# A change to a kernel

A Trainium2 kernel in raw Bass. Each change is traced through the code before it is run; then its result is given, and at the end why.

## The inputs

From the reference program:

~~~python
D_MODEL = 1024
BATCH = 1
SEQ = 128
DEPTH = 2
DEC_BATCH = 1
DEC_SEQ = 512
PAST_LEN = 128
GRID_W = 64
ATT_HEADS = 8
ATT_QK_DIM = 64
ATT_V_DIM = 2 * ATT_QK_DIM
ATT_QK_WIDTH = ATT_HEADS * 2 * ATT_QK_DIM
ATT_WIDTH = ATT_HEADS * ATT_V_DIM
ROPE_BASE = 10000.0
ROPE_AXIS_DIM = ATT_QK_DIM // 2
Q_BLOCK = 128
CONV_WIDTH = D_MODEL
CONV_K = 3
REC_HEADS = 8
REC_DK = 128
REC_DV = D_MODEL // REC_HEADS
REC_KW = REC_HEADS * REC_DK
REC_WIDTH = REC_HEADS * REC_DV
REC_CHUNK = 32
N_BRANCH = 3
PEER_HEADS = 8
PEER_N_KEYS = 128
PEER_N_EXPERTS = PEER_N_KEYS * PEER_N_KEYS
PEER_KEY_DIM = 256
PEER_HALF = PEER_KEY_DIM // 2
PEER_TOPK = 16
PEER_BLOCK = 128
LN_EPS = 1e-5
DEEPNORM_ALPHA = (2 * DEPTH) ** 0.25
DEEPNORM_BETA = (8 * DEPTH) ** -0.25
IN_SIZES = (ATT_QK_WIDTH, ATT_QK_WIDTH, ATT_WIDTH,
            CONV_WIDTH, CONV_WIDTH, CONV_WIDTH,
            REC_KW, REC_KW, REC_KW, REC_WIDTH, REC_WIDTH,
            N_BRANCH * D_MODEL)
W_IN_COLS = sum(IN_SIZES)
~~~

The reference program's inputs, by name, type and shape:

~~~text
x_prompt: float32 [1, 128, 1024]
x_sample: float32 [1, 512, 1024]
c: float32 [1, 1024]
cache_attn_k: float32 [1, 2, 128, 8, 128]
cache_attn_v: float32 [1, 2, 128, 8, 128]
state_hgrn: float32 [1, 2, 2, 8, 128, 128]
c_ctx: float32 [1024]
mod_w: float32 [2, 1024, 6144]
mod_b: float32 [2, 6144]
w_in: float32 [2, 1024, 14336]
attn_lambda: float32 [2, 4, 64]
attn_subln: float32 [2, 128]
conv_w: float32 [2, 3, 1024]
conv_b: float32 [2, 1024]
rec_lb: float32 [2, 2, 1024]
rec_norm: float32 [2, 128]
w_branch: float32 [2, 3, 1024, 1024]
w_out: float32 [2, 1024, 1024]
ln_g: float32 [2, 2, 1024]
ln_b: float32 [2, 2, 1024]
peer_wq: float32 [2, 1024, 2048]
peer_keys: float32 [2, 8, 2, 128, 128]
peer_u: float32 [2, 16384, 1024]
peer_v: float32 [2, 16384, 1024]
~~~

## The kernel

This version passes the check below. Parts that the changes do not touch are left out, as marked.

~~~python
import itertools
import math
from contextlib import ExitStack, contextmanager
import numpy as np
import concourse.bass as bass
from concourse import mybir
F32 = mybir.dt.float32
F32R = mybir.dt.float32r
U32 = mybir.dt.uint32
ALU = mybir.AluOpType
ACT = mybir.ActivationFunctionType
AX = mybir.AxisListType
P = 128
D = 1024
KT = D // P
DEPTH = 2
# ... lines 17 to 19 left out
NB = TOK // P
# ... lines 21 to 26 left out
EXPERTS = 128 * 128
PH = 8
TOPK = 16
EPS = 1e-5
ALPHA = (2 * DEPTH) ** 0.25
LOWEST = -3.0e38
# ... lines 33 to 38 left out
def fresh(name):
    return f"{name}_{next(COUNT)}"
class Steps:
    def __init__(self, eng, sem, base=0):
        self.eng, self.sem, self.base, self.n = eng, sem, base, 0
    def mark(self, ins):
        self.n += 1
        ins.then_inc(self.sem, 1)
        return self.base + self.n
    def __call__(self, ins):
        self.eng.wait_ge(self.sem, self.mark(ins))
# ... lines 50 to 63 left out
        self.engine, self.evac, self.after_on, self.after, self.after_all = engine, evac, after_on, after, after_all
# ... lines 65 to 67 left out
        self.rows, self.out_split, self.column, self.ident = rows, out_split, column, ident
# ... lines 69 to 95 left out
def projections(nc, name, jobs, ring, beside=None, then=None):
# ... lines 97 to 266 left out
def mod_bias(T, l, i, n=1):
    return T["mod_b"][l, i:i + n].rearrange("a i p n -> p (a i) n")
def mod_store(eng, T, l, i, pieces, stored, n=1):
    rows = T["mod_rows"][l, :, CHUNK * i:CHUNK * (i + n)].rearrange("a q (i g n) -> g (a q) i n", g=MOD_GROUPS, n=P)
# ... lines 271 to 280 left out
    high, low = h_split
    with ExitStack() as ctx:
        def sb(name, shape, dt=F32):
            return ctx.enter_context(nc.sbuf_tensor(fresh(name), shape, dt))
        lb_in, rows = sb("lb_in", [2, DEPTH, D]), sb("lb_out", [2, DEPTH, 2, D])
        top, total, sel = sb("lb_top", [2, 1, D]), sb("lb_total", [2, D]), sb("lb_sel", [2, DEPTH])
# ... lines 287 to 289 left out
        flat = [t[:].rearrange("p k t -> p (k t)") for t in (main, room[0], room[1])]
# ... lines 291 to 388 left out
def merge_jobs(nc, l, T, branch, h_split, branch_split, sig, merged_t, merged_split=None):
# ... lines 390 to 429 left out
        out_split = [ctx.enter_context(nc.sbuf_tensor(fresh(f"conv_out_{part}"), [P, KT, TOK], F32R)) for part in ("high", "low")]
# ... lines 431 to 471 left out
        def sb(name, shape):
            return ctx.enter_context(nc.sbuf_tensor(fresh(name), shape, F32))
        self.nc, self.T, self.one = nc, T, bass.ds(l, 1)
        self.cos, self.sin, self.turned = o_tok[:, 0, 0:LAT], o_tok[:, 0, LAT:2 * LAT], o_tok[:, 1, 0:LAT]
# ... lines 476 to 480 left out
        T, tables, lam = self.T, self.S[0], self.S[1]
# ... lines 482 to 499 left out
        V = self.nc.vector
# ... lines 501 to 509 left out
        def sb(name, shape):
            return ctx.enter_context(nc.sbuf_tensor(fresh(name), shape, F32))
# ... lines 512 to 534 left out
        def sb(name, shape):
            return ctx.enter_context(nc.sbuf_tensor(fresh(name), shape, F32))
# ... lines 537 to 541 left out
        ps_s = ctx.enter_context(nc.psum_tensor(fresh("att_ps_s"), [P, 2, 1024], F32))
# ... lines 543 to 547 left out
        def where(n):
            return n // BLOCKS, n % BLOCKS
# ... lines 550 to 611 left out
                def turn(n):
                    pe.wait_ge(mixed, n + 1)
                    if n:
                        pe.wait_ge(pt_ready, n)
                    for kb in range(width(n) // P):
                        last = nc.tensor.transpose(ps_t[:, kb * P:(kb + 1) * P], prob[n % 2][:, 0, kb * P:(kb + 1) * P], ident[:])
                    last.then_inc(transposed, 1)
# ... lines 619 to 703 left out
        def sb(n, shape):
            return ctx.enter_context(nc.sbuf_tensor(fresh(f"{name}_{n}"), shape, F32))
# ... lines 706 to 716 left out
        V, ms_done, root_done = self.nc.vector, self.S[1], self.S[2]
# ... lines 718 to 741 left out
        def sb(name, shape, dt=F32):
            return ctx.enter_context(nc.sbuf_tensor(fresh(f"scan{d}_{name}"), shape, dt))
# ... lines 744 to 750 left out
        self.nc, self.T, self.d, self.lb, self.rows, self.kk, self.head = nc, T, d, lb, rows, kk, head
# ... lines 752 to 754 left out
        T, d, head = self.T, self.d, self.head
# ... lines 756 to 825 left out
def recurrent_out(nc, l, T, h_split, o_tok, sig, merged_t, ring, ident):
    with ExitStack() as ctx:
        branch_split = [ctx.enter_context(nc.sbuf_tensor(fresh(f"rec_out_{part}"), [P, KT, TOK], F32R)) for part in ("high", "low")]
# ... lines 829 to 835 left out
        def times_gate(c):
            def after(step, m, half):
                for j in range(2):
                    h = 4 * c + 2 * half + j
                    at = slice(h * P, (h + 1) * P)
                    last = nc.vector.scalar_tensor_tensor(o_tok[:, m, at], o_tok[:, m, at], beside.rstd[:, m * HEADS + h:m * HEADS + h + 1],
# ... lines 842 to 847 left out
        turn = Turn(o_tok, branch_split, beside.column[:, 0:1], ident)
# ... lines 849 to 852 left out
        self.gate, self.gate_rows, self.turn = gate, gate_rows, turn
        self.residual, self.x_rows, self.products = residual, x_rows, products
# ... lines 855 to 882 left out
def attention_out(nc, l, T, h_split, o_tok, sig, merged_t, x_tok, norm, rows, ring, ident):
    with ExitStack() as ctx:
        branch_split = [ctx.enter_context(nc.sbuf_tensor(fresh(f"att_out_{part}"), [P, KT, TOK], F32R)) for part in ("high", "low")]
# ... lines 886 to 889 left out
        turn = Turn(o_tok, branch_split, beside.column[:, 0:1], ident)
# ... lines 891 to 923 left out
def scan(nc, l, T, d, q_t, i_tok, kk, o_tok, ring, ident, then, head):
# ... lines 925 to 928 left out
    SUB, COMPS = 32, 6
    CW = COMPS * SUB
    XW = LEVELS + 1
    LAST = LEVELS * P
    PAIRS, GP, BLOCK_PAIRS = UNITS // 2, G // 2, HEADS // 2
    OFF = 512
# ... lines 935 to 937 left out
    with ExitStack() as ctx:
        def sb(name, shape, dt=F32):
            return ctx.enter_context(nc.sbuf_tensor(fresh(f"scan{d}_{name}"), shape, dt))
# ... lines 941 to 943 left out
        sides = [r[:].rearrange("p k n -> p (k n)") for r in ring]
# ... lines 945 to 948 left out
        part, summed = sb("part", [P, 2 * CW]), sb("summed", [P, 2, SUB])
# ... lines 950 to 957 left out
        def where(n):
            return blocks[n // HEADS], n % HEADS
# ... lines 960 to 977 left out
        with stage(nc, "sc_in", "sc_gate", "sc_ln", "sc_high", "sc_low", "sc_span", "sc_exped", "sc_turned", "sc_kdec",
# ... lines 979 to 997 left out
            def _(pe):
                def turn(g):
                    x = turn_item(g)
                    ps = ps_d[x % 2]
                    if g:
                        pe.wait_ge(low_done, g)
                        pe.wait_ge(rest_ready, g)
                    if x >= 2:
                        pe.wait_ge(exped, x - 1)
                    for m, lfp in enumerate((lf_high, lf_low)):
                        nc.tensor.matmul(ps[:, 0:W], suffix[:], lfp[g % 2][:], start=m == 0, stop=m == 1)
                    for h in range(G):
                        last = nc.tensor.transpose(ps[:, 512 + h * P:512 + (h + 1) * P], cols(group(kk, g), h), ident[:])
                    last.then_inc(spans, 1)
# ... lines 1012 to 1026 left out
                def pairs(q):
# ... lines 1028 to 1031 left out
                    for j in range(2):
# ... lines 1033 to 1037 left out
                        def far(t, width, a, s):
                            at = OFF + j * P + t * SUB
# ... lines 1040 to 1105 left out
            def _(act):
# ... lines 1107 to 1120 left out
                def side(g, first, last):
# ... lines 1122 to 1154 left out
            def _(dve):
                step = Steps(dve, dve_steps)
                V = nc.vector
                def low(g):
                    dve.wait_ge(high_done, g)
                    low_part(nc, lf_low[g % 2][:], lf[:], lf_high[g % 2][:]).then_inc(low_done, 1)
# ... lines 1161 to 1165 left out
                def side_of(q):
                    at = q % GP * 2 * XW * P
# ... lines 1168 to 1174 left out
                def assemble(q):
# ... lines 1176 to 1179 left out
                    full = [P, 2, P // SUB, SUB]
# ... lines 1181 to 1184 left out
                def carry(q):
                    b, at = heads(q)
# ... lines 1187 to 1198 left out
                    for j in range(2):
                        mine = state[:, at.start + j * P:at.start + (j + 1) * P]
                        last = V.scalar_tensor_tensor(mine, mine, decay[:, q % 4 * 2 + j:q % 4 * 2 + j + 1], s[:, j * P:(j + 1) * P], ALU.mult, ALU.add)
# ... lines 1202 to 1208 left out
                for q in range(PAIRS):
# ... lines 1210 to 1214 left out
                    if q % GP == 0 and g + 2 < GROUPS:
                        low(g + 2)
                    assemble(q)
# ... lines 1218 to 1230 stand in the diff
            piece = small[i][:, used[i]:used[i] + size]
            used[i] += size
            return piece if len(shape) == 1 else piece.rearrange("p (a n) -> p a n", a=shape[0])
# ... lines 1234 to 1237 left out
        diag = [carve(1, P) for _ in range(DIAGS)]
        lists, cand = carve(1, 2, P), carve(1, TOPK * TOPK)
        hit = carve(1, 2, TOPK * TOPK).rearrange("p a (i j) -> p a i j", i=TOPK)
        w_high, w_low = ([sb(f"ex_{n}{j}", [P, KT, HALF], F32R) for j in range(2)] for n in ("wh", "wl"))
        index = [sb(f"ex_index{j}", [P, TOPK], U32) for j in range(4)]
        centred = [sb(f"ex_centred{j}", [P, TOPK]) for j in range(4)]
        dot = [sb(f"ex_dot{j}", [P, TOPK]) for j in range(2)]
# ... lines 1245 to 1250 stand in the diff
        best, pos = sb("ex_best", [P, TOPK]), sb("ex_pos", [P, TOPK], U32)
        part_u, part_f = sb("ex_partu", [P, 2, TOPK], U32), sb("ex_partf", [P, 2, TOPK])
        num = sb("ex_num", [P, 2, TOPK])
        iota, base = sb("ex_iota", [P, TOPK]), sb("ex_base", [P, DEPTH])
# ... lines 1255 to 1260 left out
        goes_on = w_next is not None
        FIRST, POOL_BLOCKS = (PH - 1) * NB, (2, 3)
        ps_y = [ctx.enter_context(nc.psum_tensor(fresh(f"ex_ps_y{j}"), [P, D], F32)) for j in range(2)]
        ps_q = ctx.enter_context(nc.psum_tensor(fresh("ex_ps_q"), [P, 2, 2 * P], F32))
        ps_s = ctx.enter_context(nc.psum_tensor(fresh("ex_ps_s"), [P, 512], F32))
        ps_h = ctx.enter_context(nc.psum_tensor(fresh("ex_ps_h"), [P, D], F32))
        LEAD = 3
        def where(n):
            return n // NB, n % NB
        def query_job(n):
# ... lines 1271 to 1282 stand in the diff
            new_psum = [ps_h, ps_y[(units - 2) % 2]]
            @block.sync
            def _(sp):
                def weights(h):
                    sp.wait_ge(low_done, h)
                    sp.dma_start(raw, query_weights(T, l, h)).then_inc(raw_in, 16)
                sp.dma_start(iota[:], T["iota"]).then_inc(loaded, 16)
                sp.dma_start(base[:], T["base"]).then_inc(loaded, 16)
# ... lines 1291 to 1301 left out
                def residual_in(b):
# ... lines 1303 to 1305 left out
                    sp.dma_start(x_tok[:, b, :], middle(b)).then_inc(x_in, 16)
                for b in range(3):
                    residual_in(b)
                sp.wait_ge(scored, units)
                sp.dma_start(g_first, T["ln_g"][bass.ds(l, 1), 0, :].to_broadcast([P, D])).then_inc(first_gb, 16)
                sp.wait_ge(routed, units)
                sp.dma_start(b_first, T["ln_b"][bass.ds(l, 1), 0, :].to_broadcast([P, D])).then_inc(first_gb, 16)
                for j, row in enumerate(("ln_g", "ln_b")):
                    sp.dma_start(gb[:, j, :], T[row][bass.ds(l, 1), 1, :].to_broadcast([P, D])).then_inc(gb_in, 16)
# ... lines 1315 to 1323 stand in the diff
                for b in range(NB):
                    sp.wait_ge(x_done, b + 1)
                    sp.dma_start(x_to(b), x_tok[:, b, :]).then_inc(stored, 16)
# ... lines 1327 to 1352 stand in the diff
                for b in POOL_BLOCKS if goes_on else ():
                    x, h = x_tok[:, b, :], h_new[:, b, :]
                    pool.wait_ge(x_done, b + 1)
                    tail(nc.gpsimd.tensor_tensor(h, x, vec[:, 0, 1, :], ALU.mult))
                    nc.gpsimd.tensor_tensor(h, h, vec[:, 0, 0, :], ALU.add).then_inc(h_by_pool, 1)
# ... lines 1358 to 1403 stand in the diff
                head = Steps(dve, head_steps)
                def centre(b):
                    V.tensor_scalar(n_tok[:, b, :], r_tok[:, b, :], mv[:, b, 0:1], root[:, b:b + 1], ALU.subtract, ALU.mult).then_inc(n_done, 1)
# ... lines 1407 to 1411 left out
                def head_low_of(b):
                    cols = slice(b * P, (b + 1) * P)
                    dve.wait_ge(h_high, b + 1)
                    low_part(nc, h_split[1][:, :, cols], head_psum[b % 2][:].rearrange("p (k t) -> p k t", k=KT), h_split[0][:, :, cols]).then_inc(h_low, 1)
                def gather_sum(n):
                    h, b = where(n)
                    dve.wait_ge(v_used, TOPK * (n + 1))
                    if n == 0:
                        dve.wait_ge(kept, 16 * NB)
                    if h == 0:
                        V.tensor_copy(y_tok[:, b, :], ps_y[n % 2][:]).then_inc(y_out, 1)
                    else:
                        V.tensor_tensor(y_tok[:, b, :], y_tok[:, b, :], ps_y[n % 2][:], ALU.add).then_inc(y_out, 1)
# ... lines 1425 to 1432 left out
                def residual(b):
                    x, y = x_tok[:, b, :], y_tok[:, b, :]
                    if b == 0:
                        dve.wait_ge(gate_in, 32)
                    dve.wait_ge(y_out, FIRST + b + 1)
                    tail(V.tensor_tensor(y, y, gate[:, b // (NB - 1), :], ALU.mult))
                    tail(V.scalar_tensor_tensor(x, x, ALPHA, y, ALU.mult, ALU.add))
                    for half in range(2):
                        tail(V.bn_stats(stats[:, b, 6 * half:6 * half + 6], x_tok[:, b, half * 512:(half + 1) * 512]))
                    tail(V.bn_aggr(mv[:, b, :], stats[:, b, :]))
                    V.tensor_scalar(mv[:, b, 1:2], mv[:, b, 1:2], EPS, None, ALU.add).then_inc(var_done, 1)
                def inverse(part, b0, b1):
                    dve.wait_ge(root_done, part + 1)
                    tail(V.reciprocal(root[:, b0:b1], root[:, b0:b1]))
                def normal_rows(b):
                    x = x_tok[:, b, :]
                    if b == 0:
                        dve.wait_ge(gb_in, 32)
                    tail(V.scalar_tensor_tensor(x, x, mv[:, b, 0:1], gb[:, 0, :], ALU.subtract, ALU.mult))
                    V.scalar_tensor_tensor(x, x, root[:, b:b + 1], gb[:, 1, :], ALU.mult, ALU.add).then_inc(x_done, 1)
                def modulated(b):
# ... lines 1454 to 1457 left out
                def behind_dot(n, s):
                    if n == units - 2:
                        if s in (5, 7):
                            again((s - 5) // 2)
                        if s in (9, 12):
                            residual(s // 3 - 3)
                    if n == units - 1:
                        if s == 1:
                            again(2)
                        if s == 3:
                            residual(2)
                        if s == 8:
                            again(3)
                        if s == 12:
                            again(4)
                        if s == 13:
                            inverse(0, 0, 3)
                            normal_rows(0)
                        if s == 14:
                            normal_rows(1)
                def new_low_of(b):
                    cols = slice(b * P, (b + 1) * P)
                    dve.wait_ge(new_high, b + 1)
                    low_part(nc, h_split[1][:, :, cols], new_psum[b % 2][:].rearrange("p (k t) -> p k t", k=KT), h_split[0][:, :, cols]).then_inc(new_low, 1)
                dve.wait_ge(head_root, 1)
# ... lines 1483 to 1489 left out
                head_low_of(1)
                centre(3)
                centre(4)
# ... lines 1493 to 1530 stand in the diff
                onward(modulated, 1)
                gather_sum(units - 2)
                residual(3)
                onward(new_low_of, 0)
                onward(new_low_of, 1)
                inverse(1, 3, 4)
                normal_rows(3)
                gather_sum(units - 1)
                residual(4)
                onward(new_low_of, 2)
                onward(new_low_of, 3)
                inverse(2, 4, 5)
                normal_rows(4)
                onward(modulated, 4)
                onward(new_low_of, 4)
            @block.scalar
            def _(act):
                def high(h):
                    if h:
                        act.wait_ge(raw_in, 16 * h)
                    if h >= 2:
                        act.wait_ge(asked, 3 * (h - 1))
                    act.activation(w_high[h % 2][:], raw if h else raw_first, ACT.Copy).then_inc(high_done, 1)
                def turn(n):
                    job = query_job(n)
                    b = where(n)[1]
                    width = 2 * P if b < NB - 1 else P
                    act.wait_ge(asked, job + 1)
                    if n == 0:
                        act.wait_ge(n_done, NB)
                    if n >= 5:
                        act.wait_ge(scored, n - 3 if b < NB - 1 else n - 2)
                    act.activation(q_t[job % 2][:, :, 0:width], ps_q[:, :, 0:width], ACT.Copy).then_inc(turned, 1)
                def rows_of(n):
# ... lines 1565 to 1570 stand in the diff
                                   ACT.Copy).then_inc(h_high, 1)
                def roots(blocks, b0, b1):
                    act.wait_ge(var_done, blocks)
                    act.activation(root[:, b0:b1], mv[:, b0:b1, 1], ACT.Sqrt).then_inc(root_done, 1)
# ... lines 1575 to 1579 left out
                turn(0)
                head_high_of(2)
                head_high_of(3)
# ... lines 1583 to 1609 stand in the diff
                    if goes_on:
                        act.wait_ge(transposed, b + 1)
                        act.activation(h_split[0][:, :, b * P:(b + 1) * P], new_psum[b % 2][:].rearrange("p (k t) -> p k t", k=KT),
                                       ACT.Copy).then_inc(new_high, 1)
                    if b == 2:
# ... lines 1615 to 1634 stand in the diff
                    pe.wait_ge(turned, job + 1)
                    if n:
                        pe.wait_ge(listed, n)
                    toks = slice(b % 2 * P, (b % 2 + 1) * P) if b < NB - 1 else slice(0, P)
                    for a in range(2):
# ... lines 1640 to 1649 stand in the diff
                    if b >= 2:
                        pe.wait_ge(h_low, b - 1)
                    for k in range(KT):
                        last = nc.tensor.transpose(head_psum[b % 2][:, k * P:(k + 1) * P], h_tok[:, b, k * P:(k + 1) * P], ident[:])
                    last.then_inc(h_turned, 1)
                def new_turn(b):
                    if b in POOL_BLOCKS:
                        pe.wait_ge(h_by_pool, POOL_BLOCKS.index(b) + 1)
# ... lines 1658 to 1664 stand in the diff
                        pe.wait_ge(new_low, b - 1)
                    for k in range(KT):
# ... lines 1667 to 1681 left out
                pe.wait_ge(h_low, 5)
                for n in range(units):
# ... lines 1684 to 1692 stand in the diff
                            new_turn((s - 8) // 3)
                for b in range(2, NB) if goes_on else ():
                    new_turn(b)
CHOICE_STEPS = 15
def token_rows(x_rows):
    return lambda b: x_rows[b * P:(b + 1) * P, :]
def trunk(nc, T, depth=DEPTH, stop=None):
    with ExitStack() as ctx:
        def sb(name, shape, dt=F32):
            return ctx.enter_context(nc.sbuf_tensor(fresh(name), shape, dt))
        ident = sb("ident", [P, P])
        main = sb("main", [P, KT, TOK])
        rooms = [sb(f"room{i}", [P, KT, PAD]) for i in range(2)]
        h_split = [sb(f"h_{part}", [P, KT, TOK], F32R) for part in ("high", "low")]
        ring = [sb(f"ring{i}", [P, KT, CHUNK]) for i in range(2)]
        norm = sb("norm_stats", [P, NB, 12]), sb("norm_mv", [P, NB, 2])
        def flat(t):
            return t[:].rearrange("p k t -> p (k t)")[:, 0:KT * TOK]
        def by_token(t):
            return flat(t).rearrange("p (b n) -> p b n", b=NB)
# ... lines 1713 to 1720 stand in the diff
        begin(nc, T, h_split, ident, ring, main, rooms)
        for l in range(depth):
# ... lines 1723 to 1725 left out
            attention(nc, l, T, h_split, by_token(rooms[0]), by_token(rooms[1]), ring, ident)
            attention_out(nc, l, T, h_split, by_token(rooms[0]), by_channel(rooms[1]), main, by_token(rooms[1]), norm, rows, ring, ident)
# ... lines 1728 to 1734 stand in the diff
    levels = np.zeros((2, P, LEVELS + 1, P), np.float32)
    mask = np.zeros((2, P, LEVELS + 1, P), np.float32)
# ... lines 1737 to 1747 left out
    for p in range(P):
        at = p // 32 * 32
# ... lines 1750 to 1756 left out
    for c in range(P):
        axis, place = (c % QK) // half, c % half
# ... lines 1759 to 1769 left out
def layouts(a):
# ... lines 1771 to 1780 left out
    return {
# ... lines 1782 to 1785 left out
        "mod_w": chunks(a["mod_w"])[[*range(DEPTH), 0]], "mod_b": mod_b[[*range(DEPTH), 0]], "w_in": w_in_chunks, "w_first": w_in_chunks[[*range(DEPTH), 0], RQ], "lam": a["attn_lambda"],
        "subln": a["attn_subln"], "conv": conv.reshape(DEPTH, 4, KT, P).transpose(0, 3, 2, 1), "rec_lb": a["rec_lb"],
# ... lines 1788 to 1794 stand in the diff
SCRATCH = {"x_rows": (TOK, D), "mod_rows": (DEPTH + 1, 2, 6 * D), "mod_silu": (P, KT, 32), "lb_rows": (2, DEPTH, 2, D)}
def build(nc, arrays, depth=DEPTH, stop=None):
# ... lines 1797 to 1814 left out
~~~

## The check

Each version is built for the chip and then run in the instruction-level simulator with its race detector on. The run must end, and the outputs must be finite and agree with the reference within bounds. A version can fail by a data race, a semaphore race, a deadlock, NaN or inf, wrong values, a read of memory that it has not written, or a refusal by the build. The simulator fills memory that was never written with NaN and refuses most reads of bytes that still belong to an earlier tile.

## Change 1, to the kernel above

~~~diff
--- before.py
+++ after.py
@@ -1218,13 +1218,14 @@
                     if q:
                         carry(q - 1)
                 carry(PAIRS - 1)
-def experts(nc, l, T, h_split, h_tok, y_tok, r_tok, norm, early, small, ident, u_in, v_in, ring, middle, x_to, w_next):
+def experts(nc, l, T, h_split, h_tok, y_tok, r_tok, norm, early, small, ident, uv_in, ring, middle, x_to, w_next):
     units = NB * PH
     with ExitStack() as ctx:
         def sb(name, shape, dt=F32):
             return ctx.enter_context(nc.sbuf_tensor(fresh(name), shape, dt))
-        U_SLOTS = V_SLOTS = DIAGS = 8
-        u_row, v_row = ([room[:].rearrange("p k n -> p (k n)")[:, s * D:(s + 1) * D] for room in rooms for s in range(4)] for rooms in (ring, early))
+        SLOTS = DIAGS = 8
+        pair_row = [room[:].rearrange("p k n -> p (k n)")[:, s * 2 * D:(s + 1) * 2 * D] for room in (*ring, *early) for s in range(2)]
+        u_row, v_row = ([row[:, side * D:(side + 1) * D] for row in pair_row] for side in range(2))
         used = [0, 0]
         def carve(i, *shape):
             size = math.prod(shape)
@@ -1245,6 +1246,7 @@
         act_v = [sb(f"ex_act{j}", [P, TOPK]) for j in range(2)]
         soft = [sb(f"ex_soft{j}", [P, TOPK]) for j in range(2)]
         total = [sb(f"ex_total{j}", [P, 1]) for j in range(2)]
+        share = [sb(f"ex_share{j}", [P, TOPK]) for j in range(2)]
         wgt = [sb(f"ex_w{j}", [P, TOPK]) for j in range(2)]
         top, top_i = sb("ex_top", [P, 2, TOPK]), sb("ex_topi", [P, 2, TOPK], U32)
         top_f = sb("ex_topf", [P, 2, TOPK])
@@ -1271,12 +1273,12 @@
             h, b = where(n)
             return 3 * h + b // 2
         with stage(nc, "ex_in", "ex_wraw", "ex_high", "ex_low", "ex_asked", "ex_turned", "ex_scored", "ex_udone", "ex_vdone", "ex_gelu",
-                   "ex_wgt", "ex_diagd", "ex_yout", "ex_going", "ex_dve", "ex_routed", "ex_recip", "ex_picking", "ex_listed", "ex_rows",
+                   "ex_wgt", "ex_diagd", "ex_yout", "ex_going", "ex_dve", "ex_routed", "ex_recip", "ex_share", "ex_softd", "ex_centred", "ex_picking", "ex_listed", "ex_rows",
                    "ex_xin", "ex_gatein", "ex_gbin", "ex_vecin", "ex_tail", "ex_var", "ex_root", "ex_xdone", "ex_hdone", "ex_tp", "ex_nhigh",
                    "ex_nlow", "ex_stored", "ex_hroot", "ex_head", "ex_n", "ex_h", "ex_htp", "ex_hhigh", "ex_hlow",
                    "ex_kept", "ex_gfirst", "ex_hpool", "ex_ptail") as (block, sems):
-            (loaded, raw_in, high_done, low_done, asked, turned, scored, u_used, v_used, gelu_done,
-             w_ready, diag_ready, y_out, going, dve_steps, routed, recip_done, picking, listed, rows_ready,
+            (loaded, raw_in, high_done, low_done, asked, turned, scored, dotted, v_used, gelu_done,
+             weighed, diag_ready, y_out, going, dve_steps, routed, recip_done, share_ready, soft_done, centred_done, picking, listed, rows_ready,
              x_in, gate_in, gb_in, vec_in, tail_steps, var_done, root_done, x_done, h_done, transposed, new_high, new_low, stored,
              head_root, head_steps, n_done, n_scaled, h_turned, h_high, h_low, kept, first_gb, h_by_pool, pool_tail) = sems
             head_psum = ps_y
@@ -1315,9 +1317,9 @@
                 for b in range(3, NB):
                     residual_in(b)
                 if goes_on:
-                    sp.wait_ge(u_used, TOPK * units - U_SLOTS // 2)
+                    sp.wait_ge(v_used, TOPK * units - SLOTS + 2)
                     sp.dma_start(ring[0][:], w_next).then_inc(stored, 16)
-                    sp.wait_ge(u_used, TOPK * units)
+                    sp.wait_ge(v_used, TOPK * units - SLOTS + 4)
                     for cond in range(2):
                         for j in range(2):
                             sp.dma_start(vec[:, cond, j, :], mod_row(T, l + 1, cond, j)).then_inc(vec_in, 16)
@@ -1327,26 +1329,14 @@
                 sp.wait_ge(stored, 16 * (NB + goes_on))
             @block.gpsimd
             def _(pool):
-                def gather(rows, arrived, table, n, s):
-                    slot = s % len(rows)
-                    nc.gpsimd.indirect_dma_start(rows[slot], None, table, bass.IndirectOffsetOnAxis(
-                        ap=index[n % 4][:, s:s + 1], axis=0)).then_inc(arrived[slot], 16)
-                for n in range(units + 1):
-                    if n < units:
-                        pool.wait_ge(routed, n + 1)
-                    for s in range(0, TOPK, 2):
-                        if n < units:
-                            if TOPK * n + s >= U_SLOTS:
-                                pool.wait_ge(u_used, TOPK * n + s + 2 - U_SLOTS)
-                            pool.sem_inc(going, 1)
-                            for j in (s, s + 1):
-                                gather(u_row, u_in, T["peer_u"], n, j)
-                        if n:
-                            if TOPK * (n - 1) + s >= V_SLOTS:
-                                pool.wait_ge(v_used, TOPK * (n - 1) + s + 2 - V_SLOTS)
-                            pool.sem_inc(going, 1)
-                            for j in (s, s + 1):
-                                gather(v_row, v_in, T["peer_v"], n - 1, j)
+                for n in range(units):
+                    pool.wait_ge(routed, n + 1)
+                    for s in range(TOPK):
+                        if TOPK * n + s >= SLOTS:
+                            pool.wait_ge(v_used, TOPK * n + s + 1 - SLOTS)
+                        pool.sem_inc(going, 1)
+                        nc.gpsimd.indirect_dma_start(pair_row[s % SLOTS], None, T["peer_uv"], bass.IndirectOffsetOnAxis(
+                            ap=index[n % 4][:, s:s + 1], axis=0)).then_inc(uv_in[s % SLOTS], 16)
                 tail = Steps(pool, pool_tail)
                 if goes_on:
                     pool.wait_ge(h_done, 1)
@@ -1358,46 +1348,92 @@
             @block.vector
             def _(dve):
                 V = nc.vector
-                def choose(n):
-                    step = Steps(dve, dve_steps, n * CHOICE_STEPS)
-                    dve.wait_ge(scored, n + 1)
-                    V.tensor_copy(lists[:], ps_s[:, 0:2 * P].rearrange("p (a n) -> p a n", a=2)).then_inc(listed, 1)
-                    dve.wait_ge(listed, n + 1)
-                    for lo in (0, 8):
+                def choose(n, part):
+                    def chosen(step, ins):
+                        ins.then_inc(dve_steps, 1)
+                        assert step <= CHOICE_STEPS
+                    def behind(step):
+                        dve.wait_ge(dve_steps, n * CHOICE_STEPS + step)
+                    full = [P, 2, TOPK, TOPK]
+                    lo = 0 if part < 4 else 8
+                    if part == 0:
+                        dve.wait_ge(scored, n + 1)
+                        V.tensor_copy(lists[:], ps_s[:, 0:2 * P].rearrange("p (a n) -> p a n", a=2)).then_inc(listed, 1)
+                    if part == 1:
+                        dve.wait_ge(listed, n + 1)
+                    if part == 3:
+                        behind(2)
+                    if part in (1, 3):
+                        dve.sem_inc(picking, 1)
+                        lo = 0 if part == 1 else 8
+                        for a in range(2):
+                            last = V.max(top[:, a, lo:lo + 8], lists[:, a, :])
+                        chosen(1 if part == 1 else 3, last)
+                    if part == 2:
+                        behind(1)
                         dve.sem_inc(picking, 1)
                         for a in range(2):
-                            last = V.max(top[:, a, lo:lo + 8], lists[:, a, :])
-                        step(last)
+                            V.max_index(top_i[:, a, 0:8], top[:, a, 0:8], lists[:, a, :])
+                            last = V.match_replace(lists[:, a, :], top[:, a, 0:8], lists[:, a, :], LOWEST)
+                        chosen(2, last)
+                    if part == 4:
+                        behind(3)
                         dve.sem_inc(picking, 1)
                         for a in range(2):
-                            last = V.max_index(top_i[:, a, lo:lo + 8], top[:, a, lo:lo + 8], lists[:, a, :])
-                            if lo == 0:
-                                last = V.match_replace(lists[:, a, :], top[:, a, 0:8], lists[:, a, :], LOWEST)
-                        step(last)
-                    V.tensor_copy(top_f[:], top_i[:])
-                    step(V.tensor_tensor(cand[:].rearrange("p (i j) -> p i j", i=TOPK), top[:, 0, :].unsqueeze(2).to_broadcast([P, TOPK, TOPK]),
-                                         top[:, 1, :].unsqueeze(1).to_broadcast([P, TOPK, TOPK]), ALU.add))
-                    dve.sem_inc(picking, 1)
-                    step(V.max(best[:, 0:8], cand[:]))
-                    dve.sem_inc(picking, 1)
-                    V.max_index(pos[:, 0:8], best[:, 0:8], cand[:])
-                    step(V.match_replace(cand[:], best[:, 0:8], cand[:], LOWEST))
-                    dve.sem_inc(picking, 1)
-                    step(V.max(best[:, 8:16], cand[:]))
-                    dve.sem_inc(picking, 1)
-                    step(V.max_index(pos[:, 8:16], best[:, 8:16], cand[:]))
-                    V.tensor_scalar(centred[n % 4][:], best[:], best[:, 0:1], None, ALU.subtract)
-                    V.tensor_scalar(part_u[:, 0], pos[:], 4, None, ALU.logical_shift_right)
-                    step(V.tensor_scalar(part_u[:, 1], pos[:], 15, None, ALU.bitwise_and))
-                    step(V.tensor_copy(part_f[:], part_u[:]))
-                    full = [P, 2, TOPK, TOPK]
-                    step(V.tensor_tensor(hit[:], part_f[:].unsqueeze(3).to_broadcast(full),
-                                         iota[:].unsqueeze(1).unsqueeze(1).to_broadcast(full), ALU.is_equal))
-                    step(V.tensor_tensor(hit[:], hit[:], top_f[:].unsqueeze(2).to_broadcast(full), ALU.mult))
-                    step(V.tensor_reduce(num[:], hit[:], AX.X, ALU.add))
-                    step(V.scalar_tensor_tensor(num[:, 0], num[:, 0], float(P), num[:, 1], ALU.mult, ALU.add))
-                    V.tensor_scalar(index[n % 4][:], num[:, 0], base[:, bass.ds(l, 1)], None, ALU.add).then_inc(routed, 1)
-                    assert step.n == CHOICE_STEPS, step.n
+                            last = V.max_index(top_i[:, a, 8:16], top[:, a, 8:16], lists[:, a, :])
+                        chosen(4, last)
+                    if part == 5:
+                        behind(4)
+                        V.tensor_copy(top_f[:], top_i[:])
+                        chosen(5, V.tensor_tensor(cand[:].rearrange("p (i j) -> p i j", i=TOPK), top[:, 0, :].unsqueeze(2).to_broadcast([P, TOPK, TOPK]),
+                                                  top[:, 1, :].unsqueeze(1).to_broadcast([P, TOPK, TOPK]), ALU.add))
+                    if part == 6:
+                        behind(5)
+                        dve.sem_inc(picking, 1)
+                        chosen(6, V.max(best[:, 0:8], cand[:]))
+                    if part == 7:
+                        behind(6)
+                        dve.sem_inc(picking, 1)
+                        V.max_index(pos[:, 0:8], best[:, 0:8], cand[:])
+                        chosen(7, V.match_replace(cand[:], best[:, 0:8], cand[:], LOWEST))
+                    if part == 8:
+                        behind(7)
+                        dve.sem_inc(picking, 1)
+                        chosen(8, V.max(best[:, 8:16], cand[:]))
+                    if part == 9:
+                        behind(8)
+                        dve.sem_inc(picking, 1)
+                        chosen(9, V.max_index(pos[:, 8:16], best[:, 8:16], cand[:]))
+                        V.tensor_scalar(centred[n % 4][:], best[:], best[:, 0:1], None, ALU.subtract).then_inc(centred_done, 1)
+                    if part == 10:
+                        behind(9)
+                        V.tensor_scalar(part_u[:, 0], pos[:], 4, None, ALU.logical_shift_right)
+                        chosen(10, V.tensor_scalar(part_u[:, 1], pos[:], 15, None, ALU.bitwise_and))
+                    if part == 11:
+                        behind(10)
+                        chosen(11, V.tensor_copy(part_f[:], part_u[:]))
+                    if part == 12:
+                        behind(11)
+                        chosen(12, V.tensor_tensor(hit[:], part_f[:].unsqueeze(3).to_broadcast(full),
+                                                   iota[:].unsqueeze(1).unsqueeze(1).to_broadcast(full), ALU.is_equal))
+                    if part == 13:
+                        behind(12)
+                        chosen(13, V.tensor_tensor(hit[:], hit[:], top_f[:].unsqueeze(2).to_broadcast(full), ALU.mult))
+                    if part == 14:
+                        behind(13)
+                        chosen(14, V.tensor_reduce(num[:], hit[:], AX.X, ALU.add))
+                    if part == 15:
+                        behind(14)
+                        chosen(15, V.scalar_tensor_tensor(num[:, 0], num[:, 0], float(P), num[:, 1], ALU.mult, ALU.add))
+                        behind(15)
+                        V.tensor_scalar(index[n % 4][:], num[:, 0], base[:, bass.ds(l, 1)], None, ALU.add).then_inc(routed, 1)
+                def shares(n):
+                    dve.wait_ge(soft_done, n + 1)
+                    if n >= 2:
+                        dve.wait_ge(weighed, TOPK * (n - 1))
+                    V.reciprocal(total[n % 2][:], total[n % 2][:]).then_inc(recip_done, 1)
+                    dve.wait_ge(recip_done, n + 1)
+                    V.tensor_scalar(share[n % 2][:], soft[n % 2][:], total[n % 2][:], None, ALU.mult).then_inc(share_ready, 1)
                 def low(h):
                     dve.wait_ge(high_done, h + 1)
                     low_part(nc, w_low[h % 2][:], raw if h else raw_first, w_high[h % 2][:]).then_inc(low_done, 1)
@@ -1493,38 +1529,42 @@
                 for b in range(2, NB):
                     scaled(b)
                 dve.wait_ge(loaded, 48)
-                choose(0)
+                for part in range(TOPK):
+                    choose(0, part)
                 head_low_of(2)
                 head_low_of(3)
-                choose(1)
+                for part in range(TOPK):
+                    choose(1, part)
                 for n in range(units):
                     h, b = where(n)
                     dve.wait_ge(rows_ready, n + 1)
                     for s in range(TOPK):
-                        row = u_row[s % U_SLOTS]
-                        dve.wait_ge(u_in[s % U_SLOTS], (l * units + n) * 32 + 16 * (s // U_SLOTS + 1))
+                        row = u_row[s % SLOTS]
+                        dve.wait_ge(uv_in[s % SLOTS], (l * units + n) * 32 + 16 * (s // SLOTS + 1))
                         V.tensor_tensor_reduce(out=row, in0=row, in1=ps_h[:], scale=1.0, scalar=0.0, op0=ALU.mult,
-                                               op1=ALU.add, accum_out=dot[n % 2][:, s:s + 1]).then_inc(u_used, 1)
+                                               op1=ALU.add, accum_out=dot[n % 2][:, s:s + 1]).then_inc(dotted, 1)
+                        if n == 0 and s == 1:
+                            head_low_of(4)
+                            shares(0)
+                        if n + 2 < units:
+                            if s == 1:
+                                choose(n + 2, 0)
+                            if s:
+                                choose(n + 2, s)
+                        if s == 7 and n + 1 < units:
+                            shares(n + 1)
+                        if n == 0 and s == 9:
+                            low(1)
+                        if s == 11 and b == NB - 1 and h + 2 < PH:
+                            low(h + 2)
                         behind_dot(n, s)
-                    dve.wait_ge(gelu_done, n + 1)
-                    V.reciprocal(total[n % 2][:], total[n % 2][:]).then_inc(recip_done, 1)
-                    dve.wait_ge(recip_done, n + 1)
-                    V.scalar_tensor_tensor(wgt[n % 2][:], act_v[n % 2][:], total[n % 2][:], soft[n % 2][:], ALU.mult, ALU.mult).then_inc(w_ready, 1)
-                    if n == 0:
-                        head_low_of(4)
-                        low(1)
-                    if n + 2 < units:
-                        choose(n + 2)
                     if n and n < units - 1:
                         gather_sum(n - 1)
-                    if b == NB - 1 and h + 2 < PH:
-                        low(h + 2)
                 def onward(step, b):
                     if goes_on:
                         step(b)
                 normal_rows(2)
                 if goes_on:
-                    dve.wait_ge(u_used, TOPK * units)
                     dve.wait_ge(vec_in, 64)
                     tail(V.tensor_scalar(vec[:, :, 1, :], vec[:, :, 1, :], 1.0, None, ALU.add))
                 onward(modulated, 0)
@@ -1565,6 +1605,11 @@
                     if n < NB:
                         act.wait_ge(n_scaled, n + 1)
                     act.activation(ps_h[:], h_tok[:, where(n)[1], :], ACT.Copy).then_inc(rows_ready, 1)
+                def soften(n):
+                    act.wait_ge(centred_done, n + 1)
+                    if n >= 2:
+                        act.wait_ge(share_ready, n - 1)
+                    act.activation(soft[n % 2][:], centred[n % 4][:], ACT.Exp, accum_out=total[n % 2][:]).then_inc(soft_done, 1)
                 def head_high_of(b):
                     act.wait_ge(h_turned, b + 1)
                     act.activation(h_split[0][:, :, b * P:(b + 1) * P], head_psum[b % 2][:].rearrange("p (k t) -> p k t", k=KT),
@@ -1583,27 +1628,31 @@
                 turn(2)
                 head_high_of(4)
                 high(1)
+                soften(0)
                 for n in range(units):
                     h, b = where(n)
-                    act.wait_ge(routed, n + 1)
-                    act.activation(soft[n % 2][:], centred[n % 4][:], ACT.Exp, accum_out=total[n % 2][:])
-                    if n == units - 1:
-                        roots(3, 0, 3)
-                    act.wait_ge(u_used, TOPK * (n + 1))
-                    act.activation(act_v[n % 2][:], dot[n % 2][:], ACT.Gelu).then_inc(gelu_done, 1)
                     if n + 1 < units:
-                        rows_of(n + 1)
-                    act.wait_ge(w_ready, n + 1)
+                        soften(n + 1)
                     for s in range(TOPK):
-                        if TOPK * n + s >= DIAGS:
-                            act.wait_ge(v_used, TOPK * n + s + 1 - DIAGS)
-                        act.activation(diag[s % DIAGS], ident[:], ACT.Copy, scale=wgt[n % 2][:, s:s + 1]).then_inc(diag_ready, 1)
-                        if s == TOPK // 2 - 2:
-                            if n and n + LEAD < units and where(n + LEAD)[1] % 2 == 0:
-                                turn(n + LEAD)
-                        if s == TOPK // 2:
-                            if b == 2 and h + 2 < PH:
-                                high(h + 2)
+                        r, at = TOPK * n + s, slice(s, s + 1)
+                        act.wait_ge(dotted, r + 1)
+                        if s == TOPK - 1 and n + 1 < units:
+                            rows_of(n + 1)
+                        act.activation(act_v[n % 2][:, at], dot[n % 2][:, at], ACT.Gelu).then_inc(gelu_done, 1)
+                        if s == 0:
+                            act.wait_ge(share_ready, n + 1)
+                        act.wait_ge(gelu_done, r + 1)
+                        act.activation(wgt[n % 2][:, at], act_v[n % 2][:, at], ACT.Copy, scale=share[n % 2][:, at]).then_inc(weighed, 1)
+                        act.wait_ge(weighed, r + 1)
+                        if r >= DIAGS:
+                            act.wait_ge(v_used, r + 1 - DIAGS)
+                        act.activation(diag[s % DIAGS], ident[:], ACT.Copy, scale=wgt[n % 2][:, at]).then_inc(diag_ready, 1)
+                        if s == 9 and n and n + LEAD < units and where(n + LEAD)[1] % 2 == 0:
+                            turn(n + LEAD)
+                        if s == 10 and b == 2 and h + 2 < PH:
+                            high(h + 2)
+                        if s == 5 and n == units - 1:
+                            roots(3, 0, 3)
                 for b in range(NB):
                     if b == 2:
                         roots(4, 3, 4)
@@ -1615,20 +1664,21 @@
                         roots(5, 4, 5)
             @block.tensor
             def _(pe):
-                def ask(n):
+                def ask(n, sides=(0, 1)):
                     h, b = where(n)
                     width = 2 * P if b < NB - 1 else P
                     job = query_job(n)
                     pe.wait_ge(low_done, h + 1)
                     if job:
                         pe.wait_ge(turned, job)
-                    for a in range(2):
+                    for a in sides:
                         w_cols, toks = slice(a * P, (a + 1) * P), slice(b * P, b * P + width)
                         for k in range(KT):
                             for m, (w, x) in enumerate(((w_high, 0), (w_high, 1), (w_low, 0))):
                                 last = nc.tensor.matmul(ps_q[:, a, 0:width], w[h % 2][:, k, w_cols], h_split[x][:, k, toks],
                                                         start=k == 0 and m == 0, stop=k == KT - 1 and m == 2)
-                    last.then_inc(asked, 1)
+                    if 1 in sides:
+                        last.then_inc(asked, 1)
                 def score(n):
                     h, b = where(n)
                     job = query_job(n)
@@ -1640,10 +1690,10 @@
                         last = nc.tensor.matmul(ps_s[:, a * P:(a + 1) * P], q_t[job % 2][:, a, toks], keys[:, 2 * h + a, :], start=True, stop=True)
                     last.then_inc(scored, 1)
                 def sums(n, s):
-                    pe.wait_ge(v_in[s % V_SLOTS], (l * units + n) * 32 + 16 * (s // V_SLOTS + 1))
+                    pe.wait_ge(uv_in[s % SLOTS], (l * units + n) * 32 + 16 * (s // SLOTS + 1))
                     pe.wait_ge(diag_ready, TOPK * n + s + 1)
                     for c in (0, 512):
-                        last = nc.tensor.matmul(ps_y[n % 2][:, c:c + 512], diag[s % DIAGS], v_row[s % V_SLOTS][:, c:c + 512], start=s == 0, stop=s == TOPK - 1)
+                        last = nc.tensor.matmul(ps_y[n % 2][:, c:c + 512], diag[s % DIAGS], v_row[s % SLOTS][:, c:c + 512], start=s == 0, stop=s == TOPK - 1)
                     last.then_inc(v_used, 1)
                 def head_turn(b):
                     pe.wait_ge(n_scaled, b + 1)
@@ -1658,7 +1708,7 @@
                     else:
                         pe.wait_ge(h_done, b + 1 if b < 2 else 3)
                     if b == 0:
-                        pe.wait_ge(u_used, TOPK * units)
+                        pe.wait_ge(dotted, TOPK * units)
                     elif b == 1:
                         pe.wait_ge(y_out, units - 1)
                     else:
@@ -1684,9 +1734,9 @@
                     if n >= 2:
                         pe.wait_ge(y_out, n - 1)
                     for s in range(TOPK):
-                        if s == 2 and n and n + LEAD < units and where(n + LEAD)[1] % 2 == 0:
-                            ask(n + LEAD)
-                        if s == TOPK - 4 and n + LEAD < units:
+                        if s in (2, 5) and n and n + LEAD < units and where(n + LEAD)[1] % 2 == 0:
+                            ask(n + LEAD, (0,) if s == 2 else (1,))
+                        if s == TOPK - 3 and n + LEAD < units:
                             score(n + LEAD)
                         sums(n, s)
                         if goes_on and n == units - 1 and s in (8, 11):
@@ -1713,8 +1763,7 @@
         def by_channel(t):
             return flat(t).rearrange("p (k t) -> p k t", k=KT)
         y_tok = by_token(main)
-        u_in = [ctx.enter_context(nc.semaphore(fresh(f"u_in{s}"))) for s in range(TOPK // 2)]
-        v_in = [ctx.enter_context(nc.semaphore(fresh(f"v_in{s}"))) for s in range(TOPK // 2)]
+        uv_in = [ctx.enter_context(nc.semaphore(fresh(f"uv_in{s}"))) for s in range(TOPK // 2)]
         middle = token_rows(T["x_rows"])
         def rows(b):
             return T["y_sample"][b * P:(b + 1) * P, :] if b < NB - 1 else T["y_prompt"]
@@ -1728,7 +1777,7 @@
             with ExitStack() as peer:
                 early = [peer.enter_context(nc.sbuf_tensor(fresh(f"early{i}"), [P, KT, CHUNK], F32)) for i in range(2)]
                 small = peer.enter_context(nc.sbuf_tensor(fresh("peer_small"), [P, 2 * D], F32))
-                experts(nc, l, T, h_split, by_token(rooms[0]), y_tok, by_token(rooms[1]), norm, early, (flat(rooms[1]), small), ident, u_in, v_in, ring, middle, rows,
+                experts(nc, l, T, h_split, by_token(rooms[0]), y_tok, by_token(rooms[1]), norm, early, (flat(rooms[1]), small), ident, uv_in, ring, middle, rows,
                         T["w_first"][bass.ds(l + 1, 1)].rearrange("a p k n -> (a p) k n") if l + 1 < depth else None)
 def constants():
     eye = np.eye(P, dtype=np.float32)
@@ -1788,7 +1837,7 @@
         "rec_norm": a["rec_norm"], "w_branch": chunks(a["w_branch"]), "w_out": chunks(a["w_out"]), "ln_g": a["ln_g"],
         "ln_b": a["ln_b"], "peer_wq": chunks(a["peer_wq"]),
         "peer_keys": a["peer_keys"].reshape(DEPTH, 2 * PH, P, P).transpose(0, 3, 1, 2),
-        "peer_u": a["peer_u"].reshape(DEPTH * EXPERTS, D), "peer_v": a["peer_v"].reshape(DEPTH * EXPERTS, D),
+        "peer_uv": np.concatenate([a["peer_u"], a["peer_v"]], axis=-1).reshape(DEPTH * EXPERTS, 2 * D),
     }
 OUTPUTS = {"y_prompt": (CTX, D), "y_sample": (LAT, D), "new_k": (DEPTH, CTX, D), "new_v": (DEPTH, CTX, D),
            "new_state": (DEPTH, 2, P, D)}
~~~

### Trace

1. Inventory in diff order.
   - Signature: `u_in, v_in` become `uv_in`. `ring` and `early` now hold eight pair rows of 2·D.
   - `share` is added, two tiles of [P, 16].
   - Stage: three semaphores are added (`share_ready`, `soft_done`, `centred_done`), and `u_used` and `w_ready` become `dotted` and `weighed`.
   - SP: the loads of `w_next` and `vec` now wait on `v_used`.
   - Pool: one gather per row.
   - DVE: `choose` is cut into parts 0 to 15, `shares` is added, and the choices move between the dots. The `u_used` wait before `vec_in` goes.
   - ACT: `soften` is added, and Gelu, weight and diagonal are done per column.
   - PE: `ask` is split by side, `sums` uses `uv_in`, and `new_turn(0)` waits on `dotted`.
   - Trunk and layouts: eight `uv_in` semaphores, and `peer_uv` of width 2·D.

2. Names against semaphores. The first row of names has 10 entries, matching `loaded` to `gelu_done`. The second has 13, `ex_wgt` to `ex_rows`, matching `weighed` to `rows_ready`. The rest is unchanged. The counts agree.

3. Pair rows. The old code cut four rows of D from each ring tile. Two rows of 2·D fill the same 4096 columns, so slots 0,1 are `ring[0]`, 2,3 are `ring[1]` and 4 to 7 are `early`. The table row is U then V, matching `side * D`. The space growth is two [P,16] tiles, which is negligible.

4. Can a gather overwrite a row in use? Gather r waits for `v_used` >= r+1-8, so sum r-8 has finished. That sum waited for `diag_ready` r-7, which ACT gives after `dotted` r-7. Both the V read and the dot's in-place write are therefore finished. For r=8 the wait is 1, for r=639 it is 632. `uv_in` for slot s%8 gets two increments of 16 per unit, and the next one on a slot is held behind the use of the previous one. Ordered.

5. Does the split of `choose` keep its counts? `chosen` runs for 1 to 15, and `behind(k)` waits for 15n+k. Loop trips s=1 run parts 0 and 1, and s=2..15 run parts 2..15. Unit 0 handles choice 2 and unit 37 handles choice 39. `behind(2)` precedes part 3's `max` over the replaced lists, `behind(4)` precedes `top_f`, and `behind(15)` precedes `index`. Each read has its wait.

6. Are `soft`, `total` and `share` protected? `soften(m)` waits for `share_ready` m-1, which covers `shares(m-2)`. `shares(m)` waits for `soft_done` m+1 and `weighed` 16(m-1), so unit m-2's readers have finished. For m=2 these are 3 and 16. At DVE unit n, s=7, `shares(n+1)` needs ACT to have finished unit n-1. ACT gets there with dots already made and PE sums of unit n-1, which need `y_out` n-2. No cycle there.

7. ACT chain. `gelu_done` r+1 stands before the Copy, and `weighed` r+1 before the diagonal. The scale operands are [P,1] columns, a form the Trainium skill's ScalarE page allows. `rows_of(n+1)` at s=15 follows `dotted` 16n+16, so `ps_h` is no longer read. The reuse of `dot[n%2]` two units later is behind the gather chain of step 4.

8. Split `ask`. Side 0 at s=2 and side 1 at s=5 share one PSUM bank of `ps_q`. Side 1's `start` clears bits, not data, as the Trainium skill's PSUM page says, and side 0's group is already complete. `asked` rises once, at side 1. ACT's `turn` at s=9 waits for it, and PE reaches s=5 with diagonals 0 to 4 only. `score` at s=13 follows. No cycle.

9. Pre-loop and unit 0. `head_low_of(4)` at s=1 waits for `h_high` 5, which ACT gives before its loop. `low(1)` at s=9 waits for `high(1)`, also before ACT's loop. PE's `h_low` 5 is then met before the first sum. Some PE lines here are left out; the printed ones show no conflict.

10. The tail with real numbers: NB=5, PH=8, units=40, TOPK·units=640. In layer 0 `goes_on` holds, since l+1 < 2. SP waits `v_used` >= `TOPK * units - SLOTS + 2` = 634, loads `ring[0]`, then waits >= 636 before the four `vec` loads. For the bytes this is right: sum 633 ends slot 1, and sum 635 ends slot 3.

11. Who produces 634 and 636? PE in unit 39. After `sums(n, s)` stands `if goes_on and n == units - 1 and s in (8, 11): new_turn((s - 8) // 3)`. After s=8 `v_used` is 16·39+9 = 633. Then `new_turn(0)` is on the PE queue before sum 9.

12. Is `new_turn(0)` satisfiable at 633? Block 0 is not in `POOL_BLOCKS`, so it waits `pe.wait_ge(h_done, b + 1 if b < 2 else 3)`, that is `h_done` >= 1, and `dotted` >= 640. The second can be met: gather 639 needs only `v_used` 632, so all rows arrive and DVE can make the last dots.

13. And `h_done` 1? It belongs to the modulation of block 0. The body of `modulated` is left out, but the printed code calls it for block 0 only at `onward(modulated, 0)`. Just before stands `dve.wait_ge(vec_in, 64)`, and no printed DVE step ahead of it would signal `h_done`. `vec_in` 64 needs the four SP loads, which stand behind `v_used` >= 634 and then 636.

14. Close the ring: PE at 633 waits for `h_done`; DVE waits for `vec_in`; SP waits for `v_used` 634; only PE's sums 9 and onward raise `v_used`. Could the increments come from elsewhere? `v_used` is raised only by `last.then_inc(v_used, 1)` in `sums`, and PE's waits sit in program order. In the earlier form SP waited for `u_used` 636 and 640, raised by DVE dots whose U rows did not depend on PE's late sums. That independence is removed. The cycle does not depend on timing.

15. Weighing. Memory reuse, choice counts, share buffers and PSUM groups are all ordered. The fault is the SP wait for sums that PE issues only after `new_turn(0)`. It is met on every schedule at the end of layer 0, with no race or bad value expected before it. The forecast is a deadlock between PE, DVE and SP.

Verdict before the run: it deadlocks (chance of passing: 3 in 100).

### Result

The version deadlocked.

~~~text
DeadlockException: Deadlock detected!
simulate(): machine quiescent with 14 timeline(s) still parked — deadlock:
  Core 0: PE waits for DVE, DVE waits for SP, SP waits for PE.
  Core 0: PE is stuck at I-33575 (EventSemaphore, just before kernel.py:1717): ex_hdone_453 (Sem211) is 0 and must be >= 1. DVE I-24694 (TensorTensor, kernel.py:1493) would add 1, but comes 3 instructions after I-24689, where DVE is stuck; 2 more instructions would add to it.
  Core 0: DVE is stuck at I-24689 (TensorSc
~~~

## Trying a fix

Step 14 found this ring. PE's stop at `ex_hdone_453`, 0 where 1 is needed, is `new_turn(0)` after sum 8; DVE's `TensorSc` stop fits the `vec` step. SP needs `v_used` 634 and 636, so `new_turn(0)` must follow sum 11.

~~~diff
--- before.py
+++ after.py
@@ -1740,6 +1740,6 @@
                             score(n + LEAD)
                         sums(n, s)
-                        if goes_on and n == units - 1 and s in (8, 11):
-                            new_turn((s - 8) // 3)
+                        if goes_on and n == units - 1 and s in (11, 14):
+                            new_turn((s - 11) // 3)
                 for b in range(2, NB) if goes_on else ():
                     new_turn(b)
~~~

After sum 11 `v_used` reaches 624 + 12 = 636, so both SP waits pass before PE asks for `h_done`. `new_turn(1)` after sum 14 needs `y_out` 39, whose `gather_sum(38)` needs only 624. Sum 15 then frees `gather_sum(39)`, and ACT's last diagonal needs only 632. The remaining risk is an overlap or wait in left-out lines, and anything in layer 1 that the deadlock hid. Chance of passing: 87 in 100.

The patched version passed the check.

The run confirms that turning blocks 0 and 1 after sums 11 and 14 breaks the ring, in the simulator only, since the patched version was not run on a chip. The patch cures the fault. It gives up sums 9 to 11 and 12 to 14 as work that could stand behind the two turns, and keeps both turns inside the unit. Moving both turns behind the loop is another place to mend.

## Why change 1 failed

A wait holds everything behind it in that engine's program, so the increments that SP asks for must stand ahead of PE's wait for what SP's loads feed. The rule comes from the code and the message. In the passing kernel SP waited for `u_used` 636 and 640, raised by DVE dots that need no late sum; change 1 moved both waits to `v_used`. The code's waits would hang a chip as well, though this was not run there.

The trace in hindsight. The forecast was right. Steps 11 to 14 decided it, and they hold. Step 13 rested on the left-out body of `modulated`; the message settles it, since a DVE TensorTensor three instructions behind the stuck one would raise `ex_hdone`. Step 10's claim that the bytes are right for the `vec` loads rests on a definition of `vec` that is left out. Step 9 admits left-out PE lines. The deadlock left the ordering claims of steps 4 to 8 unproved for the last sums; the patched version passed with those lines unchanged, and no second fault showed.

To carry over. When a merged buffer moves a load's wait from one engine's counter to another's, check whether the new producer's program holds, ahead of the increments asked for, a wait that depends on that same load. Count the semaphore at that point in the last unit.
